# A change to a kernel

A Trainium2 kernel in raw Bass. Each change is traced through the code before it is run; then its result is given, and at the end why.

## The inputs

From the reference program:

~~~python
D_MODEL = 1024
BATCH = 1
SEQ = 1024
DEPTH = 2
DEC_BATCH = 8
DEC_SEQ = 8
PAST_LEN = 256
PAGE_SIZE = 128
N_A_LAYERS = DEPTH // 2
N_B_LAYERS = DEPTH - N_A_LAYERS
D_FF = 4 * D_MODEL
EPS = 1e-6
A_HEADS = 8
A_DK = D_MODEL // A_HEADS
A_DV = D_MODEL // A_HEADS
A_QK_W = A_HEADS * A_DK
A_V_W = A_HEADS * A_DV
A_CONV = 4
A_CHUNK = 64
A_CONV_W = 2 * A_QK_W + A_V_W
A_IN_W = A_CONV_W + A_V_W + 2 * A_HEADS
B_HEADS = 8
B_HD = D_MODEL // (2 * B_HEADS)
B_QK_W = B_HEADS * 2 * B_HD
B_V_W = B_HEADS * 2 * B_HD
ROPE_THETA = 500000.0
ROT_DIM = B_HD // 4
Q_BLOCK = 128
kernel_name = "yoco_gdn_diffattn_step"
~~~

The reference program's inputs, by name, type and shape:

~~~text
x_prompt: float32 [1, 1024, 1024]
x_sample: float32 [8, 8, 1024]
cache_k: float32 [20, 128, 8, 2, 64]
cache_v: float32 [20, 128, 8, 128]
page_table: int32 [8, 2]
state_delta: float32 [1, 8, 8, 128, 128]
state_conv: float32 [1, 8, 3, 3072]
ln_mix: float32 [2, 1024]
ln_mlp: float32 [2, 1024]
w_up: float32 [2, 1024, 4096]
w_down: float32 [2, 4096, 1024]
w_in_a: float32 [1, 1024, 4112]
conv_a: float32 [1, 4, 3072]
a_log: float32 [1, 8]
dt_bias: float32 [1, 8]
o_norm_a: float32 [1, 128]
w_out_a: float32 [1, 1024, 1024]
ln_kv: float32 [1024]
w_kv: float32 [1024, 2048]
k_norm: float32 [64]
w_q_b: float32 [1, 1024, 1024]
q_norm_b: float32 [1, 64]
lam_q1: float32 [1, 64]
lam_k1: float32 [1, 64]
lam_q2: float32 [1, 64]
lam_k2: float32 [1, 64]
subln_b: float32 [1, 128]
w_out_b: float32 [1, 1024, 1024]
~~~

## The kernel

This version passes the check below. Parts that the changes do not touch are left out, as marked.

~~~python
import math
import numpy as np
import concourse.bass as bass
from concourse import mybir
F32 = mybir.dt.float32
F32R = mybir.dt.float32r
BF16 = mybir.dt.bfloat16
I32 = mybir.dt.int32
ALU = mybir.AluOpType
ACT = mybir.ActivationFunctionType
AX = mybir.AxisListType
ds = bass.ds
P = 128
# ... lines 14 to 16 left out
NB, NQ = 8, 8
NS = NB * NQ
# ... lines 19 to 28 left out
U = SEQ // P + 1
UW = U * P
# ... lines 31 to 42 left out
def causal_mask():
    j, i = np.arange(P)[:, None], np.arange(P)[None, :]
    prompt = (i >= j).astype(np.float32)
    sample = ((i >= j) & (i // NQ == j // NQ)).astype(np.float32)
# ... lines 47 to 55 left out
def rope_tables():
    pos = np.concatenate([np.arange(SEQ), np.tile(PAST + np.arange(NQ), NB), np.zeros(TP - T)]).astype(np.float32)
# ... lines 58 to 60 left out
    for m in range(2):
        for half in range(2):
            r = slice(m * B_HD + half * ROT // 2, m * B_HD + (half + 1) * ROT // 2)
            cos[r], sin[r] = np.cos(ang), np.sin(ang) * (2 * half - 1)
    return np.stack([cos, sin], 1)
class Steps:
    def __init__(self, nc, name, per=1):
        self.sem, self.per = nc.alloc_semaphore(name), per
    def at(self, i, k=None):
        v = i * self.per + (self.per if k is None else k)
        return max(v, 0) if isinstance(v, int) else v
class Slab:
    def __init__(self, n0, per=0, j=0):
# ... lines 74 to 76 left out
        self.half = n0 // 2 + (per // 2) * j
# ... lines 78 to 80 left out
def program(nc, x_prompt, x_sample, cache_k, cache_v, page_table, state_delta, state_conv,
# ... lines 82 to 87 left out
    class Region:
        def __init__(self, at):
            self.at = at
        def tensor(self, name, shape, dt=F32):
            size = int(np.prod(shape[1:])) * (2 if dt == BF16 else 4)
            t = nc.alloc_sbuf_tensor_at(name, shape, dt, offset=base + self.at)
            self.at += (size + 31) // 32 * 32
            assert self.at <= top, (name, self.at, top)
            return t
    mem = Region(0)
# ... lines 98 to 115 left out
    PS = nc.alloc_psum_tensor("ps", [P, 8, 512], F32)
# ... lines 117 to 127 left out
    def scale_slab(pool, s, g):
        pool.wait_ge(w_dma[s.slot], 16 * s.half + 16)
        if g is None:
# ... lines 131 to 134 left out
    def hi_slab(act, s):
        act.wait_ge(w_scaled.sem, w_scaled.at(s.n))
        act.wait_ge(w_used.sem, w_used.at(s.n - 2))
        nc.scalar.activation(WH[s.slot][:, :, :], RAW[s.slot][:, :, :], ACT.Copy).then_inc(w_hi.sem, 1)
# ... lines 139 to 142 left out
    def slab_products(s, bank, xh, xl, ks, chunks, cols=None, first=True, last=True):
        for k in ks:
            for t, (w, x) in enumerate(((WH, xh), (WH, xl), (WL, xh))):
                wt = w[s.slot][:, k, :] if cols is None else \
# ... lines 147 to 157 left out
    mem = Region(work_at)
# ... lines 159 to 168 left out
    keep = Region(top - 12288)
# ... lines 170 to 198 left out
    def start_sync(sp):
# ... lines 200 to 203 left out
        for t in range(U):
            if t == 4:
# ... lines 206 to 211 left out
                for m in range(2):
                    c = slice(m * B_HD, (m + 1) * B_HD)
# ... lines 214 to 221 left out
                const(BM[:, :], np.repeat(np.eye(NB, dtype=np.float32), NQ, 0), "c_batch")
# ... lines 223 to 261 left out
    def start_scalar(act):
        exp_ln_set()
        for t in range(U):
            w = tile_width(t)
            act.wait_ge(x_in[t % 4], 16 * (t // 4 + 1))
            if t == 0:
                act.wait_ge(pads.sem, pads.at(0))
            act.wait_ge(t_ss.sem, t_ss.at(t - 1))
            nc.scalar.activation(SQ0[0:w, :], XIN[t % 4][0:w, :], ACT.Square,
                                 accum_out=SSC[0:w, t:t + 1]).then_inc(t_ss.sem, 1)
            act.wait_ge(t_tr.sem, t_tr.at(t))
            b = 4 + 2 * (t % 2)
            for half in range(2):
                ins = nc.scalar.activation(XH[:, 4 * half:4 * half + 4, t * P:t * P + w],
                                           PS[:, b + half, :].rearrange("p (k c) -> p k c", k=4)[:, :, 0:w], ACT.Copy)
            ins.then_inc(t_hi.sem, 1)
        act.wait_ge(s_tr.sem, s_tr.at(0))
        nc.scalar.activation(PAR[:, :], PS[:, 3, 0:44], ACT.Copy).then_inc(s_cp.sem, 1)
        act.wait_ge(s_tr.sem, s_tr.at(1))
        nc.scalar.activation(CW[:, :, :, :].rearrange("p a b c -> p (a b c)"), PS[:, 3, 0:96], ACT.Copy).then_inc(s_cp.sem, 1)
        act.wait_ge(l_dv.sem, l_dv.at(1))
        nc.scalar.activation(LSC[:, 2:4], LSC[:, 0:2], ACT.Exp).then_inc(l_ac.sem, 1)
        act.wait_ge(s_tr.sem, s_tr.at(2))
        nc.scalar.activation(LAM[:, :], PS[:, 3, 0:2], ACT.Copy).then_inc(s_cp.sem, 1)
        act.wait_ge(s_tr.sem, s_tr.at(3))
        nc.scalar.activation(SCT[:, :, :, :, :].rearrange("p s h b w -> p (s h b w)").rearrange("p (k c) -> p k c", k=2),
                             PS[:, 4:6, 0:288], ACT.Copy).then_inc(s_cp.sem, 1)
    def start_vector(dve):
        nc.vector.memset(XH[:, :, T:TP].bitcast(F32), 0.0)
        nc.vector.memset(XL[:, :, T:TP].bitcast(F32), 0.0)
        nc.vector.memset(MIX[:, :, T:TP], 0.0)
        nc.vector.memset(RSTD[:, T:TP], 0.0)
        nc.vector.memset(PS[:, 2:4, WIDTH[2]:GRP], 0.0)
        nc.vector.memset(SSC[:, :], 0.0).then_inc(pads.sem, 1)
        dve.wait_ge(c_in, 16 * N_CONST)
        for t in range(U):
            w = tile_width(t)
            dve.wait_ge(t_ss.sem, t_ss.at(t))
            dve.wait_ge(t_bc.sem, t_bc.at(t - 2))
            nc.vector.tensor_scalar(DIAG[t % 2][0:w, 0:w], IDENT[0:w, 0:w], SSC[0:w, t:t + 1], None,
                                    ALU.mult).then_inc(t_dg.sem, 1)
            dve.wait_ge(t_hi.sem, t_hi.at(t))
            b = 4 + 2 * (t % 2)
            for half in range(2):
                c = (slice(None), slice(4 * half, 4 * half + 4), slice(t * P, t * P + w))
                ins = nc.vector.tensor_tensor(XL[c], PS[:, b + half, :].rearrange("p (k c) -> p k c", k=4)[:, :, 0:w],
                                              XH[c].bitcast(F32), ALU.subtract)
            ins.then_inc(t_lo.sem, 1)
        dve.wait_ge(r_in, 16 * N_ROWS)
        nc.vector.tensor_tensor(LPROD[:, :, :], LROW[:, :, 0, :], LROW[:, :, 1, :], ALU.mult).then_inc(l_dv.sem, 1)
        dve.wait_ge(l_dv.sem, l_dv.at(0))
        nc.vector.tensor_reduce(LSC[:, 0:2], LPROD[:, :, :], AX.X, ALU.add).then_inc(l_dv.sem, 1)
        dve.wait_ge(l_ac.sem, l_ac.at(0))
        nc.vector.tensor_tensor(LSC[:, 6:7], LSC[:, 3:4], LSC[:, 2:3], ALU.subtract).then_inc(l_dv.sem, 1)
        dve.wait_ge(l_dv.sem, l_dv.at(2))
        for c, sign in ((4, 1.0), (5, -1.0)):
            nc.vector.tensor_scalar(LSC[:, c:c + 1], LSC[:, 6:7], -LAM_INIT, sign, ALU.add, ALU.mult).then_inc(l_dv.sem, 1)
    mem = Region(work_at)
    RP = [mem.tensor(f"conv_in_prompt{i}", [P, TAPS - 1 + SEQ]) for i in range(2)]
# ... lines 321 to 327 stand in the diff
    a_at = mem.at
# ... lines 329 to 334 stand in the diff
    YY = mem.tensor("half_product", [P, U, HB])
    mem.at = a_y + UW * 4
    ATT = mem.tensor("attn_t", [P, U, P])
    a_k = mem.at
    KB = mem.tensor("k_scaled", [P, U, P])
    KD = mem.tensor("k_decayed", [P, U, P])
    VB = mem.tensor("v_scaled", [P, U, P])
    UU = [mem.tensor(f"u{i}", [P, P]) for i in range(2)]
    ST = [mem.tensor(f"state{i}", [P, P]) for i in range(2)]
    U8T = mem.tensor("u_sample_t", [P, P])
    OR = MIX[:, H - 1, :]
    U8 = mem.tensor("u_sample", [NS, P])
    assert mem.at <= top - 12288, (mem.at, top - 12288)
# ... lines 348 to 353 stand in the diff
    RN = Region(a_k).tensor("head_rstd", [P, TP])
    mem = Region(a_lt)
    WBR = mem.tensor("w_ba_raw", [P, KC, P])
    WBH = mem.tensor("w_ba_hi", [P, KC, P], F32R)
    WBL = mem.tensor("w_ba_lo", [P, KC, P], F32R)
    BAF = mem.tensor("ba_features", [P, TP])
    BA = mem.tensor("ba", [P, U, 16])
    GT = [mem.tensor(f"gate{i}", [P, H, U]) for i in range(4)]
    ADT = mem.tensor("a_log_dt", [P, 2, H])
    GZ = mem.tensor("g_by_batch", [P, H, NB])
    BO8 = mem.tensor("batch_ones", [P, P])
    BMF = mem.tensor("batch_mask_full", [P, NB])
    gp = nc.alloc_semaphore("gate_in")
    g_pool = Steps(nc, "gate_pool")
    g_pe = Steps(nc, "gate_pe")
    g_act = Steps(nc, "gate_scalar")
    g_dve = Steps(nc, "gate_vector")
    def gates_sync(sp):
        sp.wait_ge(t_dg.sem, t_dg.at(U - 1))
        sp.wait_ge(s_cp.sem, s_cp.at(3))
        end = 4 * D + 2 * H
        sp.dma_start(WBR[:, :, :], w_in_a[0, :, end - P:end].rearrange("(k p) c -> p k c", p=P)).then_inc(gp, 16)
        sp.dma_start(ADT[:, 0, :], a_log[0, :].partition_broadcast(P)).then_inc(gp, 16)
        sp.dma_start(ADT[:, 1, :], dt_bias[0, :].partition_broadcast(P)).then_inc(gp, 16)
        bo = np.kron(np.eye(P // NQ), np.ones((NQ, NQ))).astype(np.float32)
        sp.dma_start(BO8[:, :], nc.inline_tensor(bo, "c_batch_ones").ap()).then_inc(gp, 16)
        bm = np.zeros((P, NB), np.float32)
        bm[:NS] = np.repeat(np.eye(NB, dtype=np.float32), NQ, 0)
        sp.dma_start(BMF[:, :], nc.inline_tensor(bm, "c_batch_mask").ap()).then_inc(gp, 16)
    def gates_gpsimd(pool):
        pool.wait_ge(s_cp.sem, s_cp.at(0))
        pool.wait_ge(gp, 80)
        nc.gpsimd.tensor_tensor(WBR[:, :, :], WBR[:, :, :],
                                gain(G_MIX0).unsqueeze(2).to_broadcast([P, KC, P]), ALU.mult).then_inc(g_pool.sem, 1)
    def gates_tensor(pe):
        pe.wait_ge(g_dve.sem, g_dve.at(0))
        pe.wait_ge(t_lo.sem, t_lo.at(U - 1))
        pe.wait_ge(s_cp.sem, s_cp.at(3))
        for k in range(KC):
            for t, (w, x) in enumerate(((WBH, XH), (WBH, XL), (WBL, XH))):
                for g in range(3):
                    mm = nc.tensor.matmul(PS[:, 4 + g, 0:WIDTH[g]], w[:, k, :], x[:, k, g * GRP:g * GRP + WIDTH[g]],
                                          start=(k == 0 and t == 0), stop=(k == KC - 1 and t == 2))
        mm.then_inc(g_pe.sem, 1)
        pe.wait_ge(pads.sem, pads.at(1))
        pe.wait_ge(n_ln.sem, n_ln.at(1))
        for u in range(U):
            w = tile_width(u)
            mm = nc.tensor.transpose(PS[0:w, u // 3, (u % 3) * P:(u % 3 + 1) * P], BAF[:, u * P:u * P + w],
                                     IDENT[:, :])
        mm.then_inc(g_pe.sem, 1)
        pe.wait_ge(g_dve.sem, g_dve.at(10))
        for u in range(U):
            nc.tensor.matmul(PS[:, 5, u * H:(u + 1) * H], INC[:, 0 if u < U - 1 else 3, :], HSA[:, :, 0, u],
# ... lines 408 to 414 left out
    def gates_scalar(act):
        act.wait_ge(g_pool.sem, g_pool.at(0))
        nc.scalar.activation(WBH[:, :, :], WBR[:, :, :], ACT.Copy).then_inc(g_act.sem, 1)
# ... lines 418 to 439 left out
    def gates_vector(dve):
# ... lines 441 to 482 left out
        for i in range(3):
            nc.vector.memset(QKV[i][:, T:UW], 0.0)
        step(nc.vector.memset(QD[:, T:UW], 0.0))
# ... lines 486 to 497 left out
    q_ln = Steps(nc, "qk_rstd", 4)
# ... lines 499 to 528 left out
    d_uc = Steps(nc, "u_copied", U + 1)
    d_po = Steps(nc, "o_ready", U)
    d_oc = Steps(nc, "o_copied", U)
# ... lines 532 to 536 left out
    def cols(u, n=1):
        return slice(u * P, (u + n) * P)
# ... lines 539 to 546 left out
    def half_rows(v):
        return slice(v * HB, (v + 1) * HB)
    def hcols(x, n=1):
        return slice(x * HB, (x + n) * HB)
# ... lines 551 to 575 left out
    def delta_sync(sp, h, g):
        if g is not None:
# ... lines 578 to 580 left out
        sp.dma_start(SB8[:, :, :], state_delta[0, :, ds(h, 1), :, :].rearrange("b a k v -> k (a b) v")
                     ).then_inc(d_si, 16)
        if g is not None:
            load_in(sp, g, 3)
            next_head_loads(sp, g)
        if g is not None:
# ... lines 587 to 590 left out
        sp.dma_start(delta_sample[0, :, ds(h, 1), :, :].rearrange("b a k v -> k (a b) v"), SB8[:, :, :]).then_inc(d_so, 16)
        if g is not None:
# ... lines 593 to 605 left out
    def next_q(pe, h, first, last):
# ... lines 607 to 609 left out
        for i in range(first, last):
            g, k, t = i // UNIT, i % UNIT // 3, i % 3
            if i == 0:
                pe.wait_ge(w_lo.sem, w_lo.at(n.n))
                if not isinstance(h, int) or h > 0:
                    pe.wait_ge(d_oc.sem, d_oc.at(h - 1))
# ... lines 616 to 670 left out
    def delta_levels_tensor(pe, h):
        def half(r):
# ... lines 673 to 699 left out
            if L == 1:
                pe.wait_ge(d_u0.sem, d_u0.at(h, G + 1))
            pe.sem_inc(d_go, 1)
            for x in range(level_units(L, G)):
                u = 3 * G + x
                if L == LV - 1:
                    mm = nc.tensor.matmul(PS[0:HB, JOIN_BANK[r % 2], hcols(x)], YY[HB:P, u, :], UC[HB:P, u, :],
                                          start=True, stop=True)
                    continue
                for v in range(2):
                    q = half_rows(v)
                    nc.tensor.matmul(PS[q, JOIN_BANK[r % 2], hcols(x)], UC[q, u, :], YY[q, u, :], start=True, stop=True)
                for v in range(2):
                    q = half_rows(v)
                    mm = nc.tensor.matmul(PS[q, JOIN_BANK[r % 2], hcols(3 + x)], YY[q, u, :], UC[q, u, :], start=True, stop=True)
            mm.then_inc(d_pz.sem, 1)
        for r in range(NR):
            half(r)
            if r >= 1:
                join(r - 1)
            if r % 3 == 2 and r < 15:
                next_q(pe, h, 36 + 2 * (r - 2), 42 + 2 * (r - 2))
        join(NR - 1)
        for G in range(NG):
            pe.wait_ge(d_yc.sem, d_yc.at(h))
            pe.wait_ge(d_tu.sem, d_tu.at(h, NR - 2 + G))
            pe.wait_ge(d_dc.sem, d_dc.at(h, G + 1))
            for x in range(3):
                u = 3 * G + x
                mm = nc.tensor.matmul(PS[:, G, cols(x)], KB[:, u, :], UI[:, u, :], start=True, stop=True)
            mm.then_inc(d_pw.sem, 1)
        next_q(pe, h, 66, 72)
    def scan_u(pe, h, t):
        if t == 0:
            pe.wait_ge(d_tu.sem, d_tu.at(h))
        else:
            if t == 1:
                pe.wait_ge(d_wc.sem, d_wc.at(h))
            pe.wait_ge(d_uc.sem, d_uc.at(h, t))
            pe.wait_ge(d_st.sem, d_st.at(h, t))
        nc_last = nc.tensor.matmul(PS[:, 3, 0:P], UI[:, t, :], VB[:, t, :], start=True, stop=(t == 0))
        if t > 0:
            nc_last = nc.tensor.matmul(PS[:, 3, 0:P], WT[:, t, :], ST[t % 2][:, :], start=False, stop=True)
        nc_last.then_inc(d_pu.sem, 1)
    def scan_o(pe, h, t):
        if t == 0:
            pe.wait_ge(d_am.sem, d_am.at(h))
            if not (isinstance(h, int) and h == H - 1):
                pe.wait_ge(a_ev.sem, a_ev.at(4 * h + 4, 2))
        pe.wait_ge(d_uc.sem, d_uc.at(h, t + 1))
        if t > 0:
            pe.wait_ge(d_oc.sem, d_oc.at(h, t))
        if t > 0:
# ... lines 753 to 789 stand in the diff
        for b in range(3):
            pe.wait_ge(a_ev.sem, a_ev.at(n.n, b + 1) - 4)
            for t, (w, x) in enumerate(((WH, XH), (WH, XL), (WL, XH))):
                nc.tensor.matmul(PS[:, b, 0:GRP], w[n.slot][:, 0, :], x[:, 0, b * GRP:(b + 1) * GRP],
                                 start=t == 0, stop=False)
    def delta_first_window_tensor(pe):
        for s in range(4):
            n = in_slab(0, s)
            pe.wait_ge(w_lo.sem, w_lo.at(n.n))
            if s == 0:
                pe.wait_ge(n_ln.sem, n_ln.at(1))
            for k in range(KC):
                if s == 2 and 2 <= k < 5:
                    pe_norm(pe, q_pe, q_sq, q_ln, 0, k - 2)
                if s == 3 and k == 4:
                    tail_tensor(pe, None, 0)
                if s == 3 and k >= 5:
                    if k == 6:
                        pe.wait_ge(a_tc.sem, a_tc.at(0))
                    pe_norm(pe, q_pe, q_sq, q_ln, 1, k - 5)
                if s > 0 and k == 0:
                    first_products(pe, n)
                else:
                    mm = slab_products(n, 0, XH, XL, [k], KC)
            mm.then_inc(w_used.sem, 1)
    def delta_window_tensor(pe, h, g):
        for s in range(1, 4):
            if g is not None:
                n = in_slab(g, s)
                pe.wait_ge(w_lo.sem, w_lo.at(n.n))
            for k in range(KC):
                if s == 1 and k % 2 == 0:
                    scan_u(pe, h, k // 2)
                elif s == 1:
                    scan_o(pe, h, k // 2)
                elif s == 2 and k == 0:
                    scan_u(pe, h, 4)
                elif s == 2 and k >= 2 and k % 2 == 0:
                    scan_o(pe, h, 3 + k // 2)
                elif s == 2 and k >= 3:
# ... lines 830 to 842 stand in the diff
                    scan_sample_state(pe, h)
                elif s == 3 and k == 7:
                    pe_norm(pe, o_pe, o_sq, o_ln, h, 0)
                if g is not None:
                    if s == 2 and 4 <= k < 7:
                        pe_norm(pe, q_pe, q_sq, q_ln, 2 * g, k - 4)
                    if s == 3 and k == 2:
                        pe_norm(pe, q_pe, q_sq, q_ln, 2 * g + 1, 0)
                    if s == 3 and k == 3:
                        tail_tensor(pe, h, g)
                    if s == 3 and 4 <= k < 6:
# ... lines 854 to 863 stand in the diff
                    if s > 1 and k == 0:
                        first_products(pe, n)
                    else:
                        mm = slab_products(n, 0, XH, XL, [k], KC)
            if g is not None:
                mm.then_inc(w_used.sem, 1)
        pe_norm(pe, o_pe, o_sq, o_ln, h, 1)
        pe_norm(pe, o_pe, o_sq, o_ln, h, 2)
    def tail_tensor(pe, h, g):
        pe.wait_ge(a_ev.sem, a_ev.at(4 * g + 2))
        if h is None:
            pe.wait_ge(q_ln.sem, q_ln.at(2 * g, 3))
        else:
            pe.wait_ge(d_uc.sem, d_uc.at(h, U))
        for s in range(3):
            mm = nc.tensor.transpose(PS[0:27, 7, cols(s)], TAIL[:, s, :], IDENT[:, :])
        mm.then_inc(a_tp.sem, 1)
    def norm_square(act, sq, src):
        nc.scalar.activation(SQ[:, :], src, ACT.Square).then_inc(sq.sem, 1)
    def norm_ln(act, pe_s, ln, i, c, scale):
        act.wait_ge(pe_s.sem, pe_s.at(i, c + 1))
        nc.scalar.activation(RN[:, c * GRP:(c + 1) * GRP], PS[:, 6 + c % 2, 0:GRP], ACT.Ln,
                             scale=scale, bias=EPS).then_inc(ln.sem, 1)
    def norm_exp(act, ln, i):
        act.wait_ge(ln.sem, ln.at(i, 3))
        nc.scalar.activation(RN[:, :], RN[:, :], ACT.Exp, scale=-0.5).then_inc(ln.sem, 1)
    def silu(act, g, s):
        act.wait_ge(a_cv.sem, a_cv.at(3 * g + s))
        nc.scalar.activation(QKV[s][:, 0:T], QKV[s][:, 0:T], ACT.Silu).then_inc(a_si.sem, 1)
    def silu_z(act, g):
        act.wait_ge(a_ev.sem, a_ev.at(4 * g + 3))
        nc.scalar.activation(ZS[:, :], ZS[:, :], ACT.Silu).then_inc(z_si.sem, 1)
    def tail_scalar(act, g):
        act.wait_ge(a_tp.sem, a_tp.at(g))
        act.wait_ge(a_to, 32 * g)
        nc.scalar.activation(TAILT[:, :, :].rearrange("p s c -> p (s c)"), PS[0:27, 7, 0:GW],
                             ACT.Copy).then_inc(a_tc.sem, 1)
    def delta_main_scalar(act, h, slab):
        act.wait_ge(d_pu.sem, d_pu.at(h, 0))
        for G in range(NG):
            act.wait_ge(d_df.sem, d_df.at(h, G + 1))
            for x in range(3):
                u = 3 * G + x
                ins = nc.scalar.activation(DB[:, cols(u)], DT[:, cols(u)], ACT.Exp, bias=HS[:, 0, u:u + 1])
            ins.then_inc(d_ex.sem, 1)
            c = slice(G * GW, (G + 1) * GW)
            act.wait_ge(d_ex.sem, d_ex.at(h, 2 * G + 1))
            nc.scalar.activation(DT[:, c], DT[:, c], ACT.Exp).then_inc(d_ex.sem, 1)
        for G in range(NG):
            act.wait_ge(d_pg.sem, d_pg.at(h, G + 1))
            nc.scalar.activation(QD[:, G * GW:(G + 1) * GW], PS[:, G, 0:GW], ACT.Exp).then_inc(d_ec.sem, 1)
        for G in range(NG):
            act.wait_ge(d_tk.sem, d_tk.at(h, G + 1))
            if G == 0:
                act.wait_ge(o_mu.sem, o_mu.at(h, 0))
            nc.scalar.activation(g3(VB, G), b3(VT_BANK[G]), ACT.Copy)
            act.wait_ge(d_sc.sem, d_sc.at(h, G + 1))
            for x in range(3):
                u = 3 * G + x
                ins = nc.scalar.activation(KD[:, u, :], PS[:, G, cols(x)], ACT.Copy, scale=HS[:, 4, u:u + 1])
            ins.then_inc(d_vk.sem, 1)
        for r in range(NR):
            L, G = r // 3 + 1, r % 3
            n = level_units(L, G)
            if r == 12 and slab is not None:
                hi_slab(act, slab)
            act.wait_ge(d_py.sem, d_py.at(h, r + 1))
            if L == 1:
                act.wait_ge(d_kk.sem, d_kk.at(h))
            else:
                act.wait_ge(d_pz.sem, d_pz.at(h, r - 2))
            rows = slice(0, P) if L < LV - 1 else half_rows(1)
            nc.scalar.activation(gc(YY, G, n)[rows], PS[rows, G, 0:n * HB], ACT.Copy).then_inc(d_yc.sem, 1)
            if L == LV - 1:
                for v in range(2):
                    q = half_rows(v)
                    ins = nc.scalar.activation(g3(UI, G)[q, :, hcols(v)], UC[q, 3 * G:3 * G + 3, :], ACT.Copy)
                ins.then_inc(d_dc.sem, 1)
        for G in range(NG):
            act.wait_ge(d_pw.sem, d_pw.at(h, G + 1))
            act.wait_ge(d_py.sem, d_py.at(h))
            nc.scalar.activation(g3(WT, G), b3(G), ACT.Copy, scale=-1.0).then_inc(d_wc.sem, 1)
    def u_scalar(act, h, t):
        act.wait_ge(d_pu.sem, d_pu.at(h, t + 1))
        if t >= 2:
            act.wait_ge(d_ps.sem, d_ps.at(h, t - 1))
        else:
            act.wait_ge(d_ps.sem, d_ps.at(h, 0))
# ... lines 952 to 958 stand in the diff
    def o_scalar(act, h, t):
        act.wait_ge(d_po.sem, d_po.at(h, t + 1))
        if t == 0:
# ... lines 962 to 968 stand in the diff
            if s == 1:
                silu(act, 0, 0)
                exp_ln_set()
            elif s == 2:
                act.wait_ge(a_si.sem, a_si.at(0, 1))
                norm_square(act, q_sq, QKV[0][:, 0:TP])
                for c in range(3):
                    norm_ln(act, q_pe, q_ln, 0, c, 1.0)
                norm_exp(act, q_ln, 0)
                silu(act, 0, 1)
                exp_ln_set()
            elif s == 3:
                tail_scalar(act, 0)
                act.wait_ge(a_si.sem, a_si.at(0, 2))
                act.wait_ge(q_mu.sem, q_mu.at(0))
                norm_square(act, q_sq, QKV[1][:, 0:TP])
                for c in range(3):
                    norm_ln(act, q_pe, q_ln, 1, c, 1.0)
                norm_exp(act, q_ln, 1)
                silu(act, 0, 2)
                exp_ln_set()
    def delta_window_scalar(act, h, g):
        for x in range(4):
            if x == 1 and g is not None:
                hi_slab(act, in_slab(g, 2))
            u_scalar(act, h, x)
            o_scalar(act, h, x)
        if g is not None:
            silu(act, g, 0)
            exp_ln_set()
        for x in range(4):
            u_scalar(act, h, 4 + x)
            if x == 2 and g is not None:
                norm_ln(act, q_pe, q_ln, 2 * g, 1, 1.0)
            if x == 3:
                break
            o_scalar(act, h, 4 + x)
            if x == 0 and g is not None:
                act.wait_ge(a_si.sem, a_si.at(g, 1))
                act.wait_ge(d_at.sem, d_at.at(h))
                act.wait_ge(d_py.sem, d_py.at(h))
                act.wait_ge(d_pw.sem, d_pw.at(h))
                norm_square(act, q_sq, QKV[0][:, 0:TP])
                hi_slab(act, in_slab(g, 3))
            if x >= 1 and g is not None:
                norm_ln(act, q_pe, q_ln, 2 * g, 2 * x - 2, 1.0)
        if g is not None:
            norm_exp(act, q_ln, 2 * g)
            silu(act, g, 1)
            exp_ln_set()
        o_scalar(act, h, 7)
        sample_u_t_scalar(act, h)
        if g is not None:
# ... lines 1022 to 1024 left out
        if g is not None:
            hi_slab(act, in_slab(g + 1, 0))
        o_scalar(act, h, U - 1)
        if g is not None:
            act.wait_ge(q_mu.sem, q_mu.at(2 * g))
            norm_ln(act, q_pe, q_ln, 2 * g + 1, 0, 1.0)
            tail_scalar(act, g)
            norm_ln(act, q_pe, q_ln, 2 * g + 1, 1, 1.0)
            norm_ln(act, q_pe, q_ln, 2 * g + 1, 2, 1.0)
# ... lines 1034 to 1037 left out
        act.wait_ge(d_oc.sem, d_oc.at(h))
        norm_square(act, o_sq, OR[:, :])
        if g is not None:
            norm_exp(act, q_ln, 2 * g + 1)
# ... lines 1042 to 1044 left out
        if g is not None:
# ... lines 1046 to 1051 left out
    def delta_main_vector(dve, h, slab):
# ... lines 1053 to 1065 left out
        for G in range(NG):
# ... lines 1067 to 1075 left out
            nc.vector.tensor_tensor(g3(ATT, G), b3(QK_BANK[G]), w3(DT, G), ALU.mult).then_inc(d_lt.sem, 1)
# ... lines 1077 to 1088 left out
        for r in range(NR):
            L, G = r // 3 + 1, r % 3
            n = level_units(L, G)
            if r == 1:
                dve.wait_ge(d_lt.sem, d_lt.at(h))
                nc.vector.memset(UI[HB:P, :, 0:HB], 0.0)
                nc.vector.memset(UI[0:HB, U - 1, HB:P], 0.0)
            elif r == 2 and slab is not None:
                evacuate_q(dve, h + 1, 0)
            elif r in (5, 8, 11):
                c = slice((r // 3 - 1) * GW, r // 3 * GW)
                dve.wait_ge(d_ec.sem, d_ec.at(h, r // 3))
                nc.vector.tensor_tensor(QD[:, c], QD[:, c], QKV[0][:, c], ALU.mult)
            elif r == 14 and slab is not None:
# ... lines 1103 to 1113 left out
            else:
                q = half_rows(0)
                nc.vector.tensor_copy(g3(UI, G, n)[q, :, hcols(1)],
                                      PS[q, JOIN_BANK[r % 2], 0:n * HB].rearrange("p (u c) -> p u c", u=n)).then_inc(d_tu.sem, 1)
        if slab is not None:
            evacuate_q(dve, h + 1, 1)
    def state_vector(dve, h, t):
# ... lines 1121 to 1131 left out
        for half in range(2):
            b = slice(4 * half, 4 * half + 4)
            nc.vector.tensor_tensor(SB8[:, b, :], SB8[:, b, :], PS[:, 5 - half, :].rearrange("p (b c) -> p b c", b=4),
                                    ALU.add).then_inc(d_st.sem, 1)
    def conv_tap(dve, h, g, s, w):
        i = 3 * g + s
        if w == 0:
            dve.wait_ge(a_ev.sem, a_ev.at(4 * g + s))
            if s == 0 and h is not None:
# ... lines 1141 to 1144 left out
        for out, src in ((QKV[s][:, 0:SEQ], RP[s % 2][:, w:w + SEQ]),
                         (QKV[s][:, SEQ:T].rearrange("p (b q) -> p b q", b=NB), RS[s % 2][:, :, w:w + NQ])):
# ... lines 1147 to 1151 left out
    def evacuate(dve, g, s):
        n = in_slab(g, s).n
        if s == 3:
            dve.wait_ge(o_mu.sem, o_mu.at(g - 1, 1))
            dve.wait_ge(w_used.sem, w_used.at(n))
            for b in range(3):
                c = slice(b * GRP, (b + 1) * GRP)
# ... lines 1159 to 1173 left out
        nc.vector.tensor_tensor(q[:, :, o:o + NQ], PS[:, 2, r:r + NS].rearrange("p (b q) -> p b q", b=NB),
# ... lines 1175 to 1177 left out
        nc.vector.tensor_copy(TAIL[:, s, o:o + NB * o].rearrange("p (b w) -> p b w", b=NB),
                              q[:, :, NQ:NQ + o]).then_inc(a_ev.sem, 1)
    def evacuate_q(dve, g, b):
# ... lines 1181 to 1195 left out
        nc.vector.tensor_tensor(q[:, :, o:o + NQ], PS[:, bank, r:r + NS].rearrange("p (b q) -> p b q", b=NB),
# ... lines 1197 to 1200 left out
        nc.vector.tensor_copy(TAIL[:, 0, o:o + NB * o].rearrange("p (b w) -> p b w", b=NB),
                              q[:, :, NQ:NQ + o]).then_inc(a_ev.sem, 1)
    def qk_normed(dve, g, s):
        dve.wait_ge(q_ln.sem, q_ln.at(2 * g + s))
# ... lines 1205 to 1231 left out
    def gate_o(dve, h, step):
        o = MIX[:, ds(h, 1), :].rearrange("p a c -> p (a c)")
        if step == 0:
            dve.wait_ge(d_oc.sem, d_oc.at(h))
# ... lines 1236 to 1243 left out
    def delta_window_vector(dve, h, g):
        if g is not None:
            conv_weights(dve, g)
            evacuate_q(dve, g, 2)
        for s in range(1, 3):
            for x in range(4):
                if g is not None:
# ... lines 1251 to 1261 left out
            if s == 1 and g is not None:
                evacuate(dve, g, 1)
        if g is not None:
# ... lines 1265 to 1275 left out
        if g is not None:
# ... lines 1277 to 1279 left out
    def delta_main_gpsimd(pool, h):
        pool.wait_ge(d_pu.sem, d_pu.at(h, 0))
        for L in range(LV - 1):
            for G in range(NG):
# ... lines 1284 to 1295 left out
                if L == 3:
                    m = 0 if G < 2 else 1
                    nc.gpsimd.tensor_tensor(g3(ATT, G), g3(ATT, G), INC[:, m:m + 3, :], ALU.mult).then_inc(d_am.sem, 1)
# ... lines 1299 to 1310 left out
    def delta_window_gpsimd(pool, h, g):
        if g is not None:
# ... lines 1313 to 1315 left out
        pool.wait_ge(d_uc.sem, d_uc.at(h))
        pool.wait_ge(d_pz.sem, d_pz.at(h))
        nc.gpsimd.tensor_tensor(UZ[:, :, :], U8[:, :].unsqueeze(1).to_broadcast([NS, NB, P]),
# ... lines 1319 to 1321 left out
        nc.gpsimd.tensor_tensor(SB8[:, :, :], SB8[:, :, :], bc(E8[:, :]), ALU.mult).then_inc(d_uz.sem, 1)
# ... lines 1323 to 1377 left out
    mem = Region(mix_at)
    OL = mem.tensor("mix_lo", [P, H, TP], F32R)
    mem = Region(mix_at)
    HID0 = [mem.tensor(f"hidden0_{n}", [P, 4, TP], F32R) for n in ("hi", "lo")]
    mem = Region(work_at)
# ... lines 1383 to 1387 left out
    YT = Region(work_at).tensor("y_rows", [P, 2, D])
    mem = Region(work_at)
# ... lines 1390 to 1395 left out
    class Proj:
        def __init__(self, name, nb, w, mix_ready, next_gain):
# ... lines 1398 to 1405 left out
            self.sums = Steps(nc, name + "_square_sum")
# ... lines 1407 to 1419 left out
        def tensor(self, pe):
            def body(j):
                for s in range(2):
                    n = self.slab(j, s)
                    pe.wait_ge(w_lo.sem, w_lo.at(n.n))
                    pe.wait_ge(self.free.sem, self.free.at(2 * j + s - 2))
                    for k in range(KC):
                        if j == 0 and s == 0:
                            pe.wait_ge(self.lo.sem, self.lo.at(k))
                        mm = slab_products(n, 3 * s, OH, OL, [k], KC)
                    mm.then_inc(w_used.sem, 1)
            for j in range(KC // 2):
                body(j)
        def scalar(self, act):
            self.mix_ready(act)
            for k in range(KC):
                nc.scalar.activation(OH[:, k, :], MIX[:, k, :], ACT.Copy).then_inc(self.hi.sem, 1)
            def body(j):
                for s in range(2):
                    hi_slab(act, self.slab(j, s + 1))
                    act.wait_ge(self.new.sem, self.new.at(2 * j + s, 1))
                    act.wait_ge(self.sums.sem, self.sums.at(2 * j + s, 0))
# ... lines 1442 to 1470 left out
        def gpsimd(self, pool):
            pool.wait_ge(self.zero.sem, self.zero.at(0))
            def body(j, gain_next):
                for s in range(2):
                    scale_slab(pool, self.slab(j, s + 1), None if s == 0 else gain_next)
                    pool.wait_ge(self.sq.sem, self.sq.at(2 * j + s))
                    pool.wait_ge(self.sums.sem, self.sums.at(2 * j + s, 0))
                    nc.gpsimd.tensor_tensor(SQA[:, :], SQA[:, :], SQT[:, :], ALU.add).then_inc(self.sums.sem, 1)
# ... lines 1479 to 1481 left out
    class Mlp:
        def __init__(self, name, nb, layer, gain_col, before, next_gain, last):
            self.nb, self.layer, self.gain, self.next_gain, self.last = nb, layer, gain_col, next_gain, last
            self.before = before
            self.half = Steps(nc, name + "_down_half")
# ... lines 1487 to 1495 left out
            self.sums = Steps(nc, name + "_square_sum")
# ... lines 1497 to 1539 left out
        def tensor(self, pe):
            def body(part, kind, g, par, s, n, o, op, u, up, d, after):
                first = part == "head" and s == 0
                pe.wait_ge(w_lo.sem, w_lo.at(n.n))
                if kind == "up":
                    pe.wait_ge(self.free.sem, self.free.at(o - 2))
                    for k in range(KC):
                        if first:
                            self.before.x_ready(pe, k)
                        mm = slab_products(n, 3 * op, XH, XL, [k], KC)
                    mm.then_inc(w_used.sem, 1)
                    if first:
                        pe.wait_ge(self.before.sums.sem, self.before.sums.at(KC - 1))
                        for c in range(3):
                            if c == 2:
                                pe.wait_ge(self.rs.sem, self.rs.at(0, 1))
                            nc.tensor.matmul(PS[:, 6 + c % 2, 0:WIDTH[c]], ONES[:, :], SQA[:, c * GRP:c * GRP + WIDTH[c]],
                                             start=True, stop=True).then_inc(self.ss.sem, 1)
                    return
                if s == 0:
                    pe.wait_ge(self.lo.sem, self.lo.at(4 * g + 3))
                for a in range(2):
                    pe.wait_ge(self.free.sem, self.free.at(o + a - 2))
                    mm = slab_products(n, 3 * ((op + a) % 2), HID[par][0], HID[par][1], range(4), 4,
                                       cols=slice(a * P, (a + 1) * P))
                    mm.then_inc(self.half.sem if a == 0 else w_used.sem, 1)
            self.run(pe, body)
        def scalar(self, act):
            def body(part, kind, g, par, s, n, o, op, u, up, d, after):
                if after != "next" or not self.last:
# ... lines 1570 to 1578 left out
                if kind == "up":
# ... lines 1580 to 1583 left out
                    nc.scalar.activation(HID[par][0][:, s, :], t, ACT.Copy).then_inc(self.hid.sem, 1)
                elif part == "tail" and g == 7 and not self.last:
                    for a in range(2):
                        m = 2 * s + a
                        act.wait_ge(self.free.sem, self.free.at(o + a))
                        nc.scalar.activation(XH[:, m, :], ACC[:, m, :], ACT.Copy).then_inc(self.xh.sem, 1)
                        act.wait_ge(self.sums.sem, self.sums.at(m, 0))
                        nc.scalar.activation(SQT[:, :], ACC[:, m, :], ACT.Square).then_inc(self.sq.sem, 1)
            self.run(act, body)
        def vector(self, dve):
            def body(part, kind, g, par, s, n, o, op, u, up, d, after):
                if after != "next" or not self.last:
# ... lines 1596 to 1604 left out
                for a in range(2):
                    m = 2 * s + a
                    if a == 0:
                        dve.wait_ge(self.half.sem, self.half.at(d))
# ... lines 1609 to 1614 left out
                    if part == "tail" and g == 7 and not self.last:
# ... lines 1616 to 1622 left out
        def gpsimd(self, pool):
            def body(part, kind, g, par, s, n, o, op, u, up, d, after):
                if after != "next":
                    scale_slab(pool, Next(n), self.gain if after == "up" else None)
                elif not self.last:
# ... lines 1628 to 1632 left out
                elif part == "tail" and g == 7 and not self.last:
                    for a in range(2):
# ... lines 1635 to 1637 left out
                        pool.wait_ge(self.sums.sem, self.sums.at(m, 0))
                        nc.gpsimd.tensor_tensor(SQA[:, :], SQA[:, :], SQT[:, :], ALU.add).then_inc(self.sums.sem, 1)
# ... lines 1640 to 1653 left out
    mem = Region(work_at)
# ... lines 1655 to 1670 left out
    QZ = mem.tensor("q_by_batch", [P, NB * (P + NQ)])
# ... lines 1672 to 1686 left out
    PGT = Region(cw_at).tensor("page_numbers", [1, NB * NPG], I32)
    MASKF = Region(ks1_at).tensor("masks_f32", [P, 4 * P + NS])
    KCT = Region(probs1_at).tensor("cache_keys_t", [P, NB * NPG, P])
# ... lines 1690 to 1751 left out
    def gcols(g):
        return slice(g * GRP, (g + 1) * GRP)
    def att_sync(sp):
# ... lines 1755 to 1765 left out
        mask[:, 4 * P:] = np.where((q // NQ == k // NQ) & (k % NQ <= q % NQ), 0.0, NEG)
# ... lines 1767 to 1775 left out
        def key_pages(h, before=None):
            head = ds(h, 1)
            for n in range(NB * NPG):
                src = cache_k[pages[n], :, head, :, :].rearrange("a t b m d -> (a t b) (m d)")
                if n == 0 and before is not None:
                    sp.wait_ge(b_pv.sem, b_pv.at(before, SAMPLE_AT + 1))
                sp.dma_start(CP[:, n, :], src).then_inc(b_kin, 16)
        def swap(a, i):
# ... lines 1784 to 1786 left out
            for m in range(2):
                one, two = (slice(m * B_HD + c * ROT // 2, m * B_HD + (c + 1) * ROT // 2) for c in range(2))
# ... lines 1789 to 1795 left out
        def body(j, a):
            h = 2 * j + a
            last = is_head(j, a, H - 1)
            if not last:
# ... lines 1800 to 1815 left out
            if last:
# ... lines 1817 to 1829 left out
    def map_rows(m):
        return slice(m * B_HD, (m + 1) * B_HD)
# ... lines 1832 to 1848 left out
    def scores(pe, h, a, i):
        K, Q = KS[a]
        d = slice((i % 4) * P, (i % 4 + 1) * P)
# ... lines 1852 to 1882 left out
    def values(pe, h, p):
# ... lines 1884 to 1893 left out
        else:
            pe.wait_ge(b_vin, 16 * NB * NPG * (h + 1))
            for n in range(NB * NPG):
                b = n // NPG
                nc.tensor.matmul(PS[:, 6, b * NQ:(b + 1) * NQ], CP[:, n, :], PTS[:, n % NPG, b * NQ:(b + 1) * NQ],
                                 start=(n == 0), stop=False, skip_group_check=True)
            mm = nc.tensor.matmul(PS[:, 6, 0:NS], VT[0:NS, NT, :], PTS[0:NS, 2, :], start=False, stop=True,
                                  skip_group_check=True)
# ... lines 1902 to 1911 left out
    def att_first_head_tensor(pe):
        for s in range(3):
# ... lines 1914 to 1934 left out
            if s == 0:
                pe.wait_ge(mlp0.sums.sem, mlp0.sums.at(KC - 1))
# ... lines 1937 to 1941 left out
    def att_tensor(pe):
        pe.wait_ge(mlp0.free.sem, mlp0.free.at(94))
        att_first_head_tensor(pe)
        def body(j, a):
            h = 2 * j + a
            first, last = is_head(j, a, 0), is_head(j, a, H - 1)
# ... lines 1948 to 1959 left out
            if not first:
                out_sum(pe, h - 1, NT - 1)
            pe.wait_ge(b_rp.sem, b_rp.at(2 * h))
            if first:
# ... lines 1964 to 1974 left out
            if not first:
# ... lines 1976 to 1985 left out
            if not first:
# ... lines 1987 to 2005 left out
            if last:
# ... lines 2007 to 2112 left out
    def att_out(act, h, p):
# ... lines 2114 to 2117 left out
        nc.scalar.activation(OTB[p % 2][:, 0:w], PS[:, 6, 0:w], ACT.Copy).then_inc(b_oc.sem, 1)
# ... lines 2119 to 2127 left out
    def att_scalar(act):
# ... lines 2129 to 2148 left out
        def body(j, a):
            h = 2 * j + a
            first, last = is_head(j, a, 0), is_head(j, a, H - 1)
            def cache_keys(r):
# ... lines 2153 to 2155 left out
                nc.scalar.activation(KCT[:, 4 * r:4 * r + 4, :].rearrange("p n c -> p (n c)"), PS[:, 4 + r % 2, :],
                                     ACT.Copy).then_inc(b_pc.sem, 1)
            def to_token(dst, banks_of, ready, done, out_sem):
                act.wait_ge(out_sem, 32 * h)
                if dst is VT:
                    act.wait_ge(b_pv.sem, b_pv.at(h, 0))
                for g in range(3):
                    act.wait_ge(ready.sem, ready.at(h, g + 1))
                    b = banks_of[g]
                    if g < 2:
                        nc.scalar.activation(dst[:, 3 * g:3 * g + 3, :], b3(b), ACT.Copy).then_inc(done.sem, 1)
                    else:
                        nc.scalar.activation(dst[:, 6:8, :], b3(b, 2), ACT.Copy)
                        nc.scalar.activation(dst[0:NS, 8, :], PS[0:NS, b, 2 * P:3 * P], ACT.Copy).then_inc(done.sem, 1)
            cache_keys(0)
            cache_keys(1)
            if not first:
# ... lines 2173 to 2176 left out
            if not first:
                att_out(act, h - 1, NT)
            to_token(VT, (3, 7, 5), b_vt, b_vc, b_vo)
            if not first:
# ... lines 2181 to 2197 left out
            def probs_t(i):
# ... lines 2199 to 2205 left out
                nc.scalar.activation(dst, src, ACT.Copy).then_inc(b_tc.sem, 1)
# ... lines 2207 to 2209 left out
            nc.scalar.activation(PTS[:, 0:2, :].rearrange("p n c -> p (n c)"), PS[:, 5, 0:2 * NS], ACT.Copy)
            nc.scalar.activation(PTS[0:NS, 2, :], PS[0:NS, 5, 2 * NS:3 * NS], ACT.Copy).then_inc(b_sc.sem, 1)
            if last:
# ... lines 2213 to 2277 left out
    def att_vector(dve):
# ... lines 2279 to 2341 left out
        def body(j, a):
            h = 2 * j + a
            first, last = is_head(j, a, 0), is_head(j, a, H - 1)
# ... lines 2345 to 2347 left out
            for m in range(2):
# ... lines 2349 to 2351 left out
                ins = nc.vector.tensor_copy(
                    QZ[r, :].rearrange("p (b c) -> p b c", b=NB)[:, :, m * NS:m * NS + NQ],
                    q.rearrange("p (b q) -> p b q", b=NB))
            ins.then_inc(b_qz.sem, 1)
            if not first:
# ... lines 2357 to 2397 left out
            for i in range(NT):
                if i == 6 and not last:
# ... lines 2400 to 2402 left out
                if not last:
# ... lines 2404 to 2415 left out
                if not last:
# ... lines 2417 to 2443 left out
    def att_gpsimd(pool):
# ... lines 2445 to 2457 left out
        def body(j, a):
            h = 2 * j + a
            last, end = is_head(j, a, H - 1), is_head(j, a, H - 2)
            if not last:
                scale_slab(pool, att_slab(j, a + 1, 2), G_KV)
            for i in range(NT):
# ... lines 2464 to 2467 left out
                elif i == 3 and not last:
                    scale_slab(pool, att_slab(j, a + 2, 0), G_KV)
            if not last and not end:
# ... lines 2471 to 2494 left out
    def result_copy(eng, copy, half):
        for t in range(U):
# ... lines 2497 to 2500 left out
            copy(YT[0:w, t % 2, half * 512:(half + 1) * 512], PS[0:w, 4 * (t % 2) + half, :]).then_inc(y_cp[half].sem, 1)
# ... lines 2502 to 2529 left out
    def _(act):
# ... lines 2531 to 2537 left out
        result_copy(act, lambda dst, src: nc.scalar.activation(dst, src, ACT.Copy), 0)
# ... lines 2539 to 2560 left out
_OUTS = [(1, SEQ, D), (NB, NQ, D), (1, SEQ, H, 2, B_HD), (1, SEQ, H, 2 * B_HD), (NB, NQ, H, 2, B_HD),
         (NB, NQ, H, 2 * B_HD), (1, 1, H, DH, DH), (1, NB, H, DH, DH), (1, 1, TAPS - 1, CONVW),
# ... lines 2563 to 2577 left out
~~~

## The check

Each version is built for the chip and then run in the instruction-level simulator with its race detector on. The run must end, and the outputs must be finite and agree with the reference within bounds. A version can fail by a data race, a semaphore race, a deadlock, NaN or inf, wrong values, a read of memory that it has not written, or a refusal by the build. The simulator fills memory that was never written with NaN and refuses most reads of bytes that still belong to an earlier tile.

## Change 1, to the kernel above

~~~diff
--- before.py
+++ after.py
@@ -321,7 +321,6 @@
     RS = [mem.tensor(f"conv_in_sample{i}", [P, NB, TAPS - 1 + NQ]) for i in range(2)]
     QKV = [mem.tensor(f"{n}_t", [P, UW]) for n in "qkv"]
     ZS = mem.tensor("z_silu", [P, TP])
-    QD = mem.tensor("q_decayed", [P, UW])
     a_lt = mem.at
     LT = mem.tensor("lower_t", [P, U, HB])
     LX = mem.tensor("lower_cross_t", [HB, U, HB])
@@ -329,6 +328,7 @@
     AT = mem.tensor("level_t", [P, 3, U, HB])
     a_t = mem.at
     TU = mem.tensor("inverse_pair", [P, 2, U, HB])
+    QD = mem.tensor("q_decayed", [P, UW])
     a_u = mem.at
     UI = mem.tensor("inverse_t", [P, U, P])
     a_y = mem.at
@@ -348,6 +348,7 @@
     SB8 = Region(a_lt).tensor("state_sample", [P, NB, P])
     SQ = Region(a_at).tensor("squares", [P, TP])
     WT = Region(a_t).tensor("w_t", [P, U, P])
+    WQ = Region(a_t).tensor("w_t_and_q_decayed", [P, 2, UW])
     DT = Region(a_u).tensor("decay_t", [P, UW])
     DB = Region(a_y).tensor("decay_beta_t", [P, UW])
     UZ = Region(a_y).tensor("u_by_batch", [NS, NB, P])
@@ -753,37 +754,34 @@
             nc.tensor.matmul(PS[:, 4, 0:P], ST[t % 2][:, :], QD[:, cols(t)], start=True, stop=False)
         nc.tensor.matmul(PS[:, 4, 0:P], UU[t % 2][:, :], ATT[:, t, :], start=(t == 0), stop=True).then_inc(d_po.sem, 1)
         nc.tensor.matmul(PS[:, 5, 0:P], KD[:, t, :], UU[t % 2][:, :], start=True, stop=True).then_inc(d_ps.sem, 1)
-    def scan_sample_w(pe, h, first, last):
+    def scan_sample_wq(pe, h, first, last):
         if first == 0:
             pe.wait_ge(d_si, 16 * h + 16)
+            pe.wait_ge(d_uc.sem, d_uc.at(h, U - 1))
+        sums = PS[:, 3, 0:2 * P].rearrange("p (a c) -> p a c", a=2)
         for b in range(first, last):
-            nc.tensor.matmul(PS[:, 7, b * NQ:(b + 1) * NQ], SB8[:, b, :], WT[:, U - 1, b * NQ:(b + 1) * NQ],
+            c = (U - 1) * P + b * NQ
+            nc.tensor.matmul(sums[:, :, b * NQ:(b + 1) * NQ], SB8[:, b, :], WQ[:, :, c:c + NQ],
                              start=(b == 0), stop=False, skip_group_check=True)
     def scan_sample_u(pe, h):
         last = U - 1
-        nc.tensor.matmul(PS[:, 7, 0:P], VB[:, last, :], UI[:, last, :], start=False, stop=True,
+        nc.tensor.matmul(PS[:, 3, 0:P], VB[:, last, :], UI[:, last, :], start=False, stop=True,
                          skip_group_check=True).then_inc(d_pu.sem, 1)
-    def scan_sample_q(pe, h, first, last):
-        if first == 0:
-            pe.wait_ge(d_uc.sem, d_uc.at(h, U - 1))
-        for b in range(first, last):
-            nc.tensor.matmul(PS[:, 3, b * NQ:(b + 1) * NQ], SB8[:, b, :],
-                             QD[:, (U - 1) * P + b * NQ:(U - 1) * P + (b + 1) * NQ],
-                             start=(b == 0), stop=False, skip_group_check=True)
     def scan_sample_t(pe, h):
         pe.wait_ge(d_uc.sem, d_uc.at(h, U))
         pe.wait_ge(d_oc.sem, d_oc.at(h, U - 1))
         nc.tensor.transpose(PS[:, 4, 0:P], U8T[:, :], IDENT[:, :]).then_inc(d_pu.sem, 1)
     def scan_sample_o(pe, h):
         pe.wait_ge(d_uc.sem, d_uc.at(h))
-        nc.tensor.matmul(PS[:, 3, 0:NS], U8[:, :], ATT[0:NS, U - 1, 0:NS], start=False, stop=True,
+        nc.tensor.matmul(PS[:, 3, P:P + NS], U8[:, :], ATT[0:NS, U - 1, 0:NS], start=False, stop=True,
                          skip_group_check=True).then_inc(d_po.sem, 1)
     def scan_sample_state(pe, h):
         last = U - 1
         pe.wait_ge(d_uz.sem, d_uz.at(h, 1))
         pe.wait_ge(d_st.sem, d_st.at(h, U - 1))
         for half in range(2):
-            mm = nc.tensor.matmul(PS[:, 5 - half, :], KD[0:NS, last, :], UZ[:, 4 * half:4 * half + 4, :],
+            r = slice(half * NS // 2, (half + 1) * NS // 2)
+            mm = nc.tensor.matmul(PS[:, 5 - half, :], KD[r, last, :], UZ[r, 4 * half:4 * half + 4, :],
                                   start=True, stop=True)
         mm.then_inc(d_ps.sem, 1)
     def first_products(pe, n):
@@ -830,13 +828,12 @@
                     scan_u(pe, h, 4 + k // 2)
                 elif s == 3 and k == 0:
                     scan_o(pe, h, 7)
-                    scan_sample_w(pe, h, 4, NB)
+                    scan_sample_wq(pe, h, 0, 4)
                 elif s == 3 and k == 1:
+                    scan_sample_wq(pe, h, 4, NB)
                     scan_sample_u(pe, h)
-                    scan_sample_q(pe, h, 0, 4)
                 elif s == 3 and k == 2:
                     scan_sample_t(pe, h)
-                    scan_sample_q(pe, h, 4, NB)
                 elif s == 3 and k == 3:
                     scan_sample_o(pe, h)
                 elif s == 3 and k == 6:
@@ -854,10 +851,6 @@
                         if k == 4:
                             pe.wait_ge(a_tc.sem, a_tc.at(g))
                         pe_norm(pe, q_pe, q_sq, q_ln, 2 * g + 1, k - 3)
-                if s == 2 and k == 7:
-                    if g is not None:
-                        pe.wait_ge(q_ln.sem, q_ln.at(2 * g, 2))
-                    scan_sample_w(pe, h, 0, 4)
                 if g is not None:
                     if s == 1 and k == 0:
                         pe.wait_ge(d_wc.sem, d_wc.at(h))
@@ -952,7 +945,7 @@
         nc.scalar.activation(UU[t % 2][:, :], PS[:, 3, 0:P], ACT.Copy, scale=HS[:, 1, t:t + 1]).then_inc(d_uc.sem, 1)
     def sample_u_t_scalar(act, h):
         act.wait_ge(d_pu.sem, d_pu.at(h, U))
-        nc.scalar.activation(U8T[:, :], PS[:, 7, 0:P], ACT.Copy).then_inc(d_uc.sem, 1)
+        nc.scalar.activation(U8T[:, :], PS[:, 3, 0:P], ACT.Copy).then_inc(d_uc.sem, 1)
     def sample_u_scalar(act, h):
         act.wait_ge(d_pu.sem, d_pu.at(h))
         nc.scalar.activation(U8[:, :], PS[0:NS, 4, 0:P], ACT.Copy, scale=HS[0:NS, 1, U - 1:U]).then_inc(d_uc.sem, 1)
@@ -962,7 +955,7 @@
             act.wait_ge(o_mu.sem, o_mu.at(h, 0))
         w = tile_width(t)
         nc.scalar.activation(OR[:, t * P:t * P + w],
-                             PS[:, 4 if t < U - 1 else 3, 0:w], ACT.Copy).then_inc(d_oc.sem, 1)
+                             PS[:, 4, 0:w] if t < U - 1 else PS[:, 3, P:P + w], ACT.Copy).then_inc(d_oc.sem, 1)
     def delta_first_window_scalar(act):
         for s in range(4):
             hi_slab(act, Slab(s + 1))
~~~

### Trace

1. The diff, hunk by hunk.
 - Layout: `QD` leaves its place before `a_lt` and goes between `TU` and `a_u`. `LT`, `LX`, `AT`, `TU`, the overlays `SB8`, `SQ`, `WT`, and the gate buffers at `a_lt` move down.
 - New alias `WQ` [P, 2, UW] at `a_t`.
 - `scan_sample_w` and `scan_sample_q` merge into `scan_sample_wq`, output in bank 3, columns 0:256. The u sum moves from bank 7 to bank 3; the o sum moves to columns 128:192.
 - `scan_sample_state`: contraction over 32 rows per half instead of 64.
 - Window: wq at s=3, k=0 and 1; the s=2, k=7 block with its `q_ln` wait is gone.
 - ACT: `sample_u_t_scalar` and the last `o_scalar` read bank 3.

2. Does `WQ` cover `WT` and `QD` exactly? U = 9, UW = 1152. HB is 64, since `half_rows` splits 128 in two. `TU` takes 2·9·64·4 = 4608 bytes, a multiple of 32, so `QD` starts at `a_t`+4608. `WQ[:, 0, :]` is `a_t`..+4608, which is `WT` ([P, 9, 128], 4608 bytes). `WQ[:, 1, :]` is `QD`. Column c = 1024 + 8b gives `WT[:, 8, 8b:8b+8]` and the old `QD` slice. `a_u` and everything after it keep their addresses, so the total is unchanged.

3. What does the move overlap anew? The gate buffers start at `a_lt`: three of 4096 make 12288; `BAF` is at most 4608; `BA` 576; `GT` 1152; `ADT` 64; `GZ` 256; `BO8` 512; `BMF` 32. The end is at most 19488. `LT`+`LX`+`AT`+`TU` = 2304+2304+6912+4608 = 16128, so the gate tail now lies in `QD` (16128..20736), where it used to lie in `UI`.
 - The memset `QD[:, T:UW]` in `gates_vector` hits 16128+4352 = 20480..20736, beyond the gate end. It destroys no gate value.
 - The first full write of `QD` is the ACT Exp in `delta_main_scalar`. It follows waits on `d_df.at(h, G + 1)` from DVE and `d_pg` from PE, both issued after those engines' gate work. Of the gate buffers, `gates_gpsimd` touches only `WBR`, far below `QD`. Closed.

4. Other overlays: `SB8` 4096 fits inside `LT`+`LX` (4608); `SQ` fits in `AT`; `WT` equals `TU`. Their relative overlap is as it was. The start-phase buffers (lines 159 to 168) and the layout at lines 1383 to 1387 are left out, so overlap with the 4608 bytes below the old `a_lt` cannot be formed. The gate DMAs wait for `t_dg.at(U - 1)` and `s_cp.at(3)`, the last of the start copies on ACT. No printed line shows a fault there.

5. Are `WT` and `QD` tile 8 ready for wq? `scan_u` at t=1 waits `d_wc.at(h)`, all three `WT` groups. The `QD` multiply for the last group is at r = 11 on DVE; `scan_u` at t=0 waits `d_tu.at(h)`, raised by later DVE copies. Both waits are earlier in the PE queue. `SB8` has the kept `d_si` wait, now met later than before.

6. Bank 3 by hand, s=3.
 - k=0: `scan_o(7)` waits `d_uc.at(h, 8)`, then wq repeats `d_uc.at(h, U - 1)`, also 8. The ACT copies of bank 3 for t=0..7 are done.
 - b=0 has start: it clears the whole bank's bits and writes columns 0:8 and 128:136.
 - b=3, no start: bits clear at 24:32 and 152:160, so it overwrites. b=7 ends at 64 and 192.
 - k=1, `scan_sample_u`, start False: columns 0:64 accumulate onto the negated-W product, and 64:128 have clear bits and overwrite. This is the sum bank 7 held. The PSUM page of the Trainium skill gives this idiom: one first flag for the bank, disjoint columns for the groups.
 - k=3, `scan_sample_o` accumulates on 128:192, whose bits are set.
 Nothing issues a second start in the bank between these.

7. Could ACT read bank 3 while PE writes it? ACT's U8T copy waits `d_pu.at(h, U)` = 9: eight `scan_u` and `scan_sample_u`. PE next runs slab products in banks 0..2. `scan_sample_t` waits `d_uc.at(h, U)` = 9 before it uses bank 4, and `scan_sample_o` waits `d_uc.at(h)` = 10 before touching bank 3. The last `o_scalar` waits `d_po.at(h, 9)` and reads `P:P + 64`, all written. The reading of a partial group is synchronised, and the matmuls carry `skip_group_check`.

8. The removed `q_ln.at(2 * g, 2)` wait guarded bank 7 against `norm_ln` c=1. Who needs it next? `tail_tensor` at s=3, k=3 writes bank 7 and, with h given, waits only `d_uc.at(h, U)` and `a_ev`. The ninth `d_uc` comes from `sample_u_t_scalar`, which ACT issues after all three `norm_ln` of 2g and after `norm_exp`, whose own wait is `q_ln.at(2g, 3)`. ACT is strict FIFO, so bank 7's reader is done. Before that, no PE write to bank 7 stands in the new order except `pe_norm` c=1 of 2g itself. The wait is covered.

9. `SB8` and deadlock. GpSimd scales `SB8` after `d_uc.at(h)`, which needs `d_pu.at(h)`, raised by `scan_sample_t`; every wq read now precedes that on PE. The old code read `SB8` after it, so the order is tighter. The added wait value 8 is already met by `scan_o(7)`; `d_pu`, `d_po`, `d_ps` and `d_uc` counts per head are the same. No new cycle appears.

10. Is the state product still complete? Row b·8+q holds batch b; `UZ` is `U8` masked by batch. Half 0 needs batches 0..3, rows 0:32; half 1 needs batches 4..7, rows 32:64. The dropped rows multiplied zeros. Both operands start at partition 0 or 32, which is a legal row tile. The two row tiles may run together, but write banks 5 and 4, so the row-tile bank conflict does not arise. Bank 5's reader is closed by `d_st.at(h, U - 1)`; bank 4's by `d_uz`, which follows `d_uc.at(h)`. The increment on the last matmul suffices since matmuls complete in order.

11. Operands: wq's moving pattern [128, 2, 8] and output [128, 2, 8] keep partitions in dim 0, 16 columns, inside one bank, all F32. The next head's `TU` and `QD` writes follow `d_pu.at(h, 0)` or PE products issued after wq.

12. Forecast: every traced place closes. The riskiest new access is the shared bank 3, closed by `d_uc.at(h, U)` and the single start at b == 0; next is `QD` over the gate tail, closed by the `d_df` wait. What remains is the unseen start-phase layout. The version is expected to pass.

Verdict before the run: it passes the check (chance of passing: 88 in 100).

### Result

The version read memory that it had not written, or went out of bounds.

~~~text
RuntimeError: Attempt to read data for sbuf tensor w_t_and_q_decayed_118 (id: 74) accessed memory that's potentially conflicting with
  - q_decayed_102 (line 93, 
~~~

## Trying a fix

The message refuses a read through `w_t_and_q_decayed_118` (id 74) because its bytes may conflict with `q_decayed_102`; line 93 belongs to that second tensor's allocation, and the text is cut there. Change 1 adds `WQ` as a third allocation at `a_t`. In `delta_main_scalar`, Exp fills `QD`, DVE multiplies it, and the copies of `PS` banks write `WT`. `scan_sample_wq` then reads both through `WQ`, which nothing writes. The addresses agree, as step 2 computes, but the bytes belong to the tensors that wrote them. The `WT` half has the same slip and is likely in the cut part. A repair must give writer and reader one tensor. Making `WT` and `QD` views of `WQ` does this at every use and keeps the paired matmul.

~~~diff
--- before.py
+++ after.py
@@ -329,5 +329,5 @@
     a_t = mem.at
     TU = mem.tensor("inverse_pair", [P, 2, U, HB])
-    QD = mem.tensor("q_decayed", [P, UW])
+    mem.at += UW * 4
     a_u = mem.at
     UI = mem.tensor("inverse_t", [P, U, P])
@@ -348,6 +348,7 @@
     SB8 = Region(a_lt).tensor("state_sample", [P, NB, P])
     SQ = Region(a_at).tensor("squares", [P, TP])
-    WT = Region(a_t).tensor("w_t", [P, U, P])
     WQ = Region(a_t).tensor("w_t_and_q_decayed", [P, 2, UW])
+    WT = WQ[:, 0, :].rearrange("p (u c) -> p u c", u=U)
+    QD = WQ[:, 1, :]
     DT = Region(a_u).tensor("decay_t", [P, UW])
     DB = Region(a_y).tensor("decay_beta_t", [P, UW])
~~~

Every write of `WT` and `QD` now goes through `WQ`, so the paired read meets its own bytes. The reserved 4608 bytes keep `a_u` and the total unchanged. `TU` still overlays only the first half, so reads of `QD` stay clear of it if ownership is kept by byte. Slicing a view again is already done with `OR`. The remaining risks are left-out helpers such as `g3` taking a view, the moved start-phase overlap, and a fault in the later shared-bank or split-state code. Chance of passing: 82 in 100.

The patched version passed the check.

The run confirms that reads through `WQ` are accepted once `WT` and `QD` are views of it, and that the shared bank 3, the split state product and the moved layout pass the same check; the patched version was not run on a chip. The patch quiets the ownership check: addresses, instructions and waits stay the same. It gives up no overlap and no part of the change.

## Why change 1 failed

The deciding rule comes from the stated check: most reads of bytes that still belong to another tensor are refused, even where the two tensors cover the same addresses and a wait orders the write before the read.

In the passing kernel, `scan_sample_w` read `WT` and `scan_sample_q` read `QD`, each under the name that had written it, so the rule never met the pair.

By the code only the checker objects: the bytes and layout agree, and `d_wc.at(h)` and `d_tu.at(h)` order the writes before the read. The repair satisfies the ownership check rather than curing a hardware fault.

The trace in hindsight. Step 2 computes the addresses rightly but asks too little. It asked "Does `WQ` cover `WT` and `QD` exactly?" and stopped at matching addresses: "`WQ[:, 0, :]` is `a_t`..+4608, which is `WT`". The trace then took equal bytes for a legal read. Step 5 then asked whether the bytes were written in time, and step 11 checked shapes, dtype and bank; neither asked under which tensor they were written.

The printed code showed it: `WQ` is a separate `Region(a_t).tensor(...)`, hence a separate `alloc_sbuf_tensor_at`, and the diff uses it only as an operand that is read.

Step 12 ranked bank 3 and the gate tail as the riskiest accesses and left the new name out. Its "every traced place closes" and its forecast of a pass were false, since the read through `WQ` in step 5 is refused. The recounted numbers of steps 2 and 3 hold (4608, 16128, 19488, 20480), as do the wait values of steps 7 and 8. The patched version passed with the bank 3 sums, the split state product and the layout of the change as they were, so no second fault showed there.

To carry over. When a change reads existing buffers through a newly allocated tensor over the same bytes, check that the bytes were written through that tensor or views of it, since matching addresses and waits do not satisfy this simulator's ownership check.
